# Two-layer trunk of retention and attention with adaptive normalization

A Trainium2 kernel in Tile, and a series of changes to it. Each change is traced through the code, then its result is given.

The kernel runs a retention layer and then an attention layer over 512 rows of width 1024, with modulation and gates computed from `cond`. Activations and weights are split into a high and a low float32r part, so each product is three TensorE matmuls accumulated in PSUM banks of the `pm` and `pa` pools. ScalarE and VectorE evacuate the banks, GpSimd does small powers and scalings, and SP loads weights through the two-slot `raw`, `whi` and `wlo` tags. `go` runs the projection units one by one and, after each, runs the side work that `at` has queued for that count. Tile orders readers behind writers and slot reuse behind release, and `tc.keep_in_program_order` pins each chosen DMA or dot behind an instruction that the code writes earlier for its own engine.

## The inputs

The reference program's inputs, by name, type and shape:

~~~text
x: float32 [1, 512, 1024]
c: float32 [1, 1024]
positions: int32 [1, 512]
norm_g: float32 [2, 1024]
ada_w: float32 [2, 1024, 3072]
ada_b: float32 [2, 3072]
ret_w_in: float32 [1, 1024, 6144]
ret_gn_g: float32 [1, 2048]
ret_w_out: float32 [1, 2048, 1024]
att_w_in: float32 [1, 1024, 8192]
att_q_g: float32 [1, 128]
att_k_g: float32 [1, 128]
att_rel_bias: float32 [1, 16, 257]
att_w_out: float32 [1, 2048, 1024]
~~~

## The kernel

This version passes the check below.

~~~python
import math
from contextlib import ExitStack
import numpy as np
import concourse.bass as bass
import concourse.tile as tile
from concourse import mybir
from concourse.masks import make_identity
from concourse._compat import with_exitstack
F32 = mybir.dt.float32
F32R = mybir.dt.float32r
I32 = mybir.dt.int32
AF = mybir.ActivationFunctionType
ALU = mybir.AluOpType
P = 128
S = 512
D = 1024
NT = S // P
NK = D // P
W2 = 2 * D
RH = 4
AH = 16
EPS = 1e-6
NEG = -1e30
MAGIC = 12582912.0
def _two_pi_parts():
    c1 = math.floor(2 * math.pi * 2**9) / 2**9
    r = 2 * math.pi - c1
    c2 = math.floor(r * 2**21) / 2**21
    return c1, c2, r - c2
def f32(ap):
    return ap.bitcast(F32)
@with_exitstack
def hybrid_trunk_kernel(
    ctx: ExitStack,
    tc: tile.TileContext,
    x: bass.AP,
    c_row: bass.AP,
    positions: bass.AP,
    norm_t: bass.AP,
    ada_t: bass.AP,
    ada_bt: bass.AP,
    ret_w_in: bass.AP,
    ret_gn_t: bass.AP,
    ret_w_out: bass.AP,
    att_w_in: bass.AP,
    att_qg_t: bass.AP,
    att_kg_t: bass.AP,
    att_bias: bass.AP,
    att_w_out: bass.AP,
    inv_freq: bass.AP,
    decay: bass.AP,
    out: bass.AP,
):
    nc = tc.nc
    PS = bass.MemoryType.PSUM
    cp = ctx.enter_context(tc.tile_pool(name="cp", bufs=1))
    hp = ctx.enter_context(tc.tile_pool(name="hp", bufs=1))
    wp = ctx.enter_context(tc.tile_pool(name="wp", bufs=2))
    np_ = ctx.enter_context(tc.tile_pool(name="np", bufs=4))
    sp = ctx.enter_context(tc.tile_pool(name="sp", bufs=4))
    pm = ctx.enter_context(tc.tile_pool(name="pm", bufs=4, space=PS))
    pa = ctx.enter_context(tc.tile_pool(name="pa", bufs=4, space=PS))
    cond = cp.tile([P, D], F32, name="cond")
    xs = [cp.tile([P, D], F32, name=f"x_{t}") for t in range(NT)]
    for t in range(NT):
        nc.sync.dma_start(xs[t], x[t * P : (t + 1) * P, :])
        if t == 2:
            nc.sync.dma_start(cond, c_row.broadcast_to([P, D]))
    ng = cp.tile([P, 2, NK], F32, name="ng")
    nc.gpsimd.dma_start(ng, norm_t)
    bt = cp.tile([P, 2, 24], F32, name="bt")
    nc.gpsimd.dma_start(bt, ada_bt)
    gn = cp.tile([P, 16], F32, name="gn")
    nc.gpsimd.dma_start(gn, ret_gn_t)
    qg = cp.tile([P, 1], F32, name="qg")
    nc.gpsimd.dma_start(qg, att_qg_t)
    kg = cp.tile([P, 1], F32, name="kg")
    nc.gpsimd.dma_start(kg, att_kg_t)
    ident = cp.tile([P, P], F32, name="ident")
    make_identity(nc, ident)
    ones = cp.tile([P, P], F32, name="ones")
    nc.vector.memset(ones, 1.0)
    ones_r = cp.tile([P, P], F32R, name="ones_r")
    nc.vector.tensor_copy(ones_r, ones)
    mhalf = cp.tile([P, 32], F32, name="mhalf")
    nc.gpsimd.memset(mhalf, -0.5)
    tick = cp.tile([P, 8], F32, name="tick")
    nc.vector.memset(tick, 0.0)
    with tc.high_priority():
        nc.scalar.activation(tick, tick, AF.Silu)
    nc.scalar.activation(cond, cond, AF.Silu)
    kq = cp.tile([P, 1], F32, name="kq")
    nc.vector.tensor_scalar(kq, qg, kg, float(P**-0.5), ALU.mult, ALU.mult)
    hT = {}
    def new_h(layer):
        hT["h"] = hp.tile([P, NK, S], F32R, tag="hTh", name=f"hTh_{layer}")
        hT["l"] = hp.tile([P, NK, S], F32R, tag="hTl", name=f"hTl_{layer}")
    mod = cp.tile([P, 2, 24], F32, name="mod")
    gs = cp.tile([P, 2, NK], F32, name="gs")
    sh = cp.tile([P, 2, NK], F32, name="sh")
    gates = [cp.tile([P, D], F32, name=f"gate_{i}") for i in range(2)]
    def rstd_of(ss, n, w):
        ms = sp.tile([P, w], F32, tag="ms", name="ms")
        nc.gpsimd.tensor_scalar(ms, ss, 1.0 / n, EPS, ALU.mult, ALU.add)
        rs = sp.tile([P, w], F32, tag="rs", name="rs")
        nc.gpsimd.tensor_tensor(rs, ms, mhalf[:, :w], ALU.pow)
        return rs
    def ada_dot(raw, layer, block):
        return nc.vector.tensor_tensor_reduce(
            raw, raw, cond, 1.0, 0.0, ALU.mult, ALU.add, mod[:, layer, block : block + 1]
        )
    def ada_finish(layer, b0, n):
        m, b = mod[:, layer, b0 : b0 + n], bt[:, layer, b0 : b0 + n]
        if b0 < NK:
            nc.vector.tensor_tensor(sh[:, layer, b0 : b0 + n], m, b, ALU.add)
            return
        nc.vector.tensor_tensor(m, m, b, ALU.add)
        if b0 < 2 * NK:
            g0 = b0 - NK
            nc.vector.scalar_tensor_tensor(
                gs[:, layer, g0 : g0 + n], m, 1.0, ng[:, layer, g0 : g0 + n], ALU.add, ALU.mult
            )
            return
        ps = pa.tile([P, n, P], F32, tag="pa", name=f"gp_{layer}_{b0}")
        for j in range(n):
            diag = np_.tile([P, P], F32, tag="diag", name=f"diag_{layer}_{b0 + j}", bufs=2)
            nc.vector.tensor_scalar(diag, ident, m[:, j : j + 1], None, ALU.mult)
            nc.tensor.matmul(ps[:, j, :], ones, diag, start=True, stop=True)
        g0 = (b0 - 2 * NK) * P
        nc.scalar.activation(
            gates[layer][:, g0 : g0 + n * P], ps.rearrange("p a b -> p (a b)"), AF.Copy
        )
    def column_sums(blocks, name):
        n = len(blocks)
        ps = pa.tile([P, n, P], F32, tag="pa", name=name)
        for j, a in enumerate(blocks):
            nc.tensor.transpose(ps[:, j, :], a, ident)
        sums = sp.tile([P, n], F32, tag=f"sums{n}", name=f"sums_{name}")
        nc.vector.tensor_reduce(sums, ps, mybir.AxisListType.X, ALU.add)
        return sums
    def norm_rows(t, tag, vector=False):
        xn, ss = [], sp.tile([P, 2], F32, tag="ss", name=f"ss_{tag}_{t}")
        for half in range(2):
            xh = np_.tile([P, 512], F32, tag="p", name=f"xn_{tag}_{t}_{half}", bufs=6)
            src = xs[t][:, half * 512 : (half + 1) * 512]
            if vector:
                nc.vector.tensor_tensor_reduce(
                    xh, src, src, 1.0, 0.0, ALU.mult, ALU.add, ss[:, half : half + 1]
                )
            else:
                nc.scalar.activation(xh, src, AF.Square, accum_out=ss[:, half : half + 1])
            xn.append(xh)
        s1 = sp.tile([P, 16], F32, tag="s1", name=f"s1_{tag}_{t}")
        nc.vector.tensor_tensor(s1[:, 0:1], ss[:, 0:1], ss[:, 1:2], ALU.add)
        rs = rstd_of(s1[:, 0:1], D, 1)
        for half in range(2):
            src = xs[t][:, half * 512 : (half + 1) * 512]
            nc.vector.tensor_scalar(xn[half], src, rs, None, ALU.mult)
        return xn
    def norm_tile(layer, t):
        xn = norm_rows(t, layer)
        tsl = slice(t * P, (t + 1) * P)
        for half in range(2):
            ps = pa.tile([P, 4, P], F32, tag="pa", name=f"hp_{layer}_{t}_{half}")
            for k in range(4):
                nc.tensor.transpose(ps[:, k, :], xn[half][:, k * P : (k + 1) * P], ident)
            h = np_.tile([P, 4, P], F32, tag="nat", name=f"h_{layer}_{t}_{half}")
            for k in range(4):
                kt = half * 4 + k
                g1, s1 = gs[:, layer, kt : kt + 1], sh[:, layer, kt : kt + 1]
                if half == 0:
                    nc.vector.tensor_scalar(h[:, k, :], ps[:, k, :], g1, s1, ALU.mult, ALU.add)
                else:
                    nc.scalar.activation(h[:, k, :], ps[:, k, :], AF.Identity, bias=s1, scale=g1)
            ksl = slice(half * 4, half * 4 + 4)
            nc.scalar.activation(hT["h"][:, ksl, tsl], h, AF.Copy)
            nc.vector.tensor_tensor(hT["l"][:, ksl, tsl], h, f32(hT["h"][:, ksl, tsl]), ALU.subtract)
    def load(parts, name, width=512, scale=None, w=None, k0=0, k1=4, pinned=False):
        if w is None:
            w = (
                wp.tile([P, 4, 512], F32, tag="raw", name=f"raw_{name}"),
                wp.tile([P, 4, 512], F32R, tag="whi", name=f"whi_{name}"),
                wp.tile([P, 4, 512], F32R, tag="wlo", name=f"wlo_{name}"),
            )
        raw, hi, lo = w
        for dst, src in parts:
            dma = nc.sync.dma_start(
                raw[:, k0:k1, dst], src[k0 * P : k1 * P].rearrange("(k p) n -> p k n", p=P)
            )
            if pinned:
                tc.keep_in_program_order(dma)
        raw, hi, lo = (a[:, k0:k1, :width] for a in w)
        if scale is not None:
            nc.gpsimd.tensor_tensor(
                raw, raw, scale.unsqueeze(1).broadcast_to([P, k1 - k0, width]), ALU.mult
            )
        nc.scalar.activation(hi, raw, AF.Copy)
        nc.vector.tensor_tensor(lo, raw, f32(hi), ALU.subtract)
        return w
    def nat_mm(ps, ah, al, tsl, w, kt0, first, last, ks=range(4)):
        _, wh, wl = w
        for k in ks:
            a_h, a_l = ah(kt0 + k)[:, tsl], al(kt0 + k)[:, tsl]
            nc.tensor.matmul(ps, a_h, wh[:, k, :], start=first and k == 0, stop=False)
            nc.tensor.matmul(ps, a_h, wl[:, k, :], start=False, stop=False)
            nc.tensor.matmul(ps, a_l, wh[:, k, :], start=False, stop=last and k == 3)
    def tr_mm(ps, csl, w, kt0, first, last, ks=range(4)):
        _, wh, wl = w
        for k in ks:
            h, l = hT["h"][:, kt0 + k, :], hT["l"][:, kt0 + k, :]
            nc.tensor.matmul(ps, wh[:, k, csl], h, start=first and k == 0, stop=False)
            nc.tensor.matmul(ps, wh[:, k, csl], l, start=False, stop=False)
            nc.tensor.matmul(ps, wl[:, k, csl], h, start=False, stop=last and k == 3)
    hh = lambda kt: hT["h"][:, kt, :]
    hl = lambda kt: hT["l"][:, kt, :]
    class Chunk:
        def __init__(self, name, w_in, cols, transposed, evac, pool=pm, tag="pm"):
            self.name, self.w_in, self.cols, self.evac = name, w_in, cols, evac
            self.transposed, self.pool, self.tag = transposed, pool, tag
            self.width = sum(d.stop - d.start for d, _ in cols)
            self.n = self.width // P if transposed else 4
            self.ps = []
        def load(self, half, ks=range(4), parts=None):
            rows = slice(half * 512, (half + 1) * 512)
            self.w = load(
                [(d, self.w_in[rows, c0 : c0 + d.stop - d.start]) for d, c0 in self.cols],
                f"{self.name}_{half}", self.width, w=self.w if ks[0] else parts,
                k0=ks[0], k1=ks[-1] + 1, pinned=self.name == "rqk0_2",
            )
        def unit(self, half, u, ks=range(4)):
            if half == 0 and ks[0] == 0:
                self.ps.append(
                    self.pool.tile([P, 512], F32, tag=self.tag, name=f"pm_{self.name}_{u}")
                )
            sl = slice(u * P, (u + 1) * P)
            if self.transposed:
                tr_mm(self.ps[u], sl, self.w, half * 4, half == 0, half == 1, ks)
            else:
                nat_mm(self.ps[u], hh, hl, sl, self.w, half * 4, half == 0, half == 1, ks)
            if half == 1 and ks[-1] == 3:
                self.evac(u, self.ps[u])
        def units(self, halves=(0, 1), loaded=False):
            for half in halves:
                for u in range(self.n):
                    def one(half=half, u=u):
                        if u == 0 and not loaded:
                            self.load(half)
                        self.unit(half, u)
                    yield one
    now = [0]
    later = {}
    def at(u, fn, *args):
        later.setdefault(max(u, now[0]), []).append((fn, args))
    def go(units):
        for one in units:
            one()
            now[0] += 1
            for u in sorted(later):
                if u <= now[0]:
                    for fn, args in later.pop(u):
                        fn(*args)
    ALLC = slice(0, 512)
    def split(hi, lo, src):
        part = nc.scalar.activation(hi, src, AF.Copy)
        nc.vector.tensor_tensor(lo, src, f32(hi), ALU.subtract)
        return part
    def out_proj(name, w_out, row0, ys, gate, store=None, t_outer=False, done=None, rstd=None):
        ws = [None, None]
        def unit(half, t):
            csl = slice(half * 512, (half + 1) * 512)
            if ws[half] is None:
                ws[half] = load(
                    [(ALLC, w_out[row0 : row0 + 512, csl])], f"{name}_{half}", scale=gate[:, csl],
                )
            yh, yl = ys()
            pool, tag = (pm, "pm") if store is None or t < 2 else (pa, "pa")
            ps = pool.tile([P, 512], F32, tag=tag, name=f"po_{name}_{half}_{t}")
            nat_mm(ps, lambda k: yh[k], lambda k: yl[k], slice(t * P, (t + 1) * P), ws[half], 0, True, True)
            if rstd is None:
                nc.vector.tensor_tensor(xs[t][:, csl], ps, xs[t][:, csl], ALU.add)
            else:
                rs = rstd()[:, t : t + 1]
                nc.vector.scalar_tensor_tensor(
                    xs[t][:, csl], ps, rs, xs[t][:, csl], ALU.mult, ALU.add
                )
            if half == 1 and done is not None:
                done(t)
            if store is not None:
                nc.scalar.dma_start(store[t * P : (t + 1) * P, csl], xs[t][:, csl])
        order = [(h, t) for t in range(NT) for h in range(2)]
        if not t_outer:
            order.sort()
        for h, t in order:
            yield lambda h=h, t=t: unit(h, t)
    new_h(0)
    h256 = slice(0, 256)
    first = [
        Chunk("rv0", ret_w_in, [(ALLC, 2 * D)], False, None),
        Chunk("rqk0_0", ret_w_in, [(h256, 0)], True, None, pa, "pa"),
    ]
    with tc.tile_pool(name="st", bufs=1) as st:
        xT = st.tile([P, NK, S], F32, name="xT")
        wv = [[wp.tile([P, 4, 512], F32R, tag=a, name=f"{a}_rv0_{z}") for a in ("whi", "wlo")] for z in range(2)]
        wq = [[st.tile([P, 4, 256], F32R, name=f"{a}_rqk0_0_{z}") for a in ("whi", "wlo")] for z in range(2)]
        bt1 = st.tile([P, NK], F32, name="bt1")
        nc.gpsimd.tensor_scalar(bt1, bt[:, 0, NK : 2 * NK], 1.0, None, ALU.add)
        for t in range(NT):
            xn = norm_rows(t, 0, t % 2 == 1)
            for half in range(2):
                ps = pa.tile([P, 4, P], F32, tag="pa", name=f"hp_0_{t}_{half}")
                for k in range(4):
                    nc.tensor.transpose(ps[:, k, :], xn[half][:, k * P : (k + 1) * P], ident)
                nc.scalar.activation(
                    xT[:, half * 4 : half * 4 + 4, t * P : (t + 1) * P], ps, AF.Copy
                )
        rows = ada_t[0, : 2 * D].rearrange("(g q p) k -> q p g k", g=2, q=NK)
        def prepare(kt):
            raw = st.tile([P, 2, D], F32, tag="ada", name=f"ada_0_{kt}", bufs=4)
            tc.keep_in_program_order(nc.sync.dma_start(raw, rows[kt]))
            rw = st.tile([P, 768], F32, tag="rw", name=f"rw_{kt}", bufs=4)
            ksl = slice(kt * P, (kt + 1) * P)
            nc.sync.dma_start(rw[:, :512], ret_w_in[ksl, 2 * D : 2 * D + 512])
            nc.sync.dma_start(rw[:, 512:], ret_w_in[ksl, 0:256])
            ada_dot(raw[:, 1, :], 0, NK + kt)
            g1, s1 = gs[:, 0, kt : kt + 1], sh[:, 0, kt : kt + 1]
            nc.vector.scalar_tensor_tensor(
                g1, mod[:, 0, NK + kt : NK + kt + 1], bt1[:, kt : kt + 1], ng[:, 0, kt : kt + 1],
                ALU.add, ALU.mult,
            )
            ada_dot(raw[:, 0, :], 0, kt)
            nc.gpsimd.tensor_tensor(s1, mod[:, 0, kt : kt + 1], bt[:, 0, kt : kt + 1], ALU.add)
            half, k = divmod(kt, 4)
            for (hi, lo), src in ((wv[half], rw[:, :512]), (wq[half], rw[:, 512:])):
                split(hi[:, k, :], lo[:, k, :], src)
            h = np_.tile([P, S], F32, tag="nat", name=f"h_0_{kt}")
            nc.scalar.activation(h, xT[:, kt, :], AF.Identity, bias=s1, scale=g1)
            split(hT["h"][:, kt, :], hT["l"][:, kt, :], h)
        def products(kt):
            for ch, w in zip(first, (wv, wq)):
                ch.w = (None, *w[kt // 4])
                for u in range(ch.n):
                    ch.unit(kt // 4, u, range(kt % 4, kt % 4 + 1))
        prepare(0)
        for kt in range(NK - 1):
            prepare(kt + 1)
            products(kt)
    offs = (0, 512, 896, 1152)
    def probabilities(pool):
        pth = pool.tile([P, 1408], F32R, name="pth")
        ptl = pool.tile([P, 1408], F32R, name="ptl")
        zero = pool.tile([P, P], F32, name="zero")
        nc.gpsimd.memset(zero, 0.0)
        for pp in (pth, ptl):
            nc.vector.tensor_copy(pp[:, 1152:1280], zero)
        return pth, ptl
    with ExitStack() as l0:
        rp = l0.enter_context(tc.tile_pool(name="rp", bufs=1))
        pth, ptl = probabilities(rp)
        cos = rp.tile([P, S], F32, name="cos")
        sin = rp.tile([P, S], F32, name="sin")
        def rope_tables():
            posi = np_.tile([P, S], I32, tag="nat", name="posi")
            nc.gpsimd.dma_start(posi, positions.broadcast_to([P, S]))
            tiny = rp.tile([P, 64], F32, name="tiny")
            ifr, hpi = tiny[:, 0:1], tiny[:, 1:2]
            nc.gpsimd.dma_start(ifr, inv_freq)
            nc.gpsimd.memset(hpi, math.pi / 2)
            posf = np_.tile([P, S], F32, tag="nat", name="posf")
            nc.vector.tensor_copy(posf, posi)
            ang = np_.tile([P, S], F32, tag="nat", name="ang")
            nc.vector.tensor_scalar(ang, posf, ifr, None, ALU.mult)
            c1, c2, c3 = _two_pi_parts()
            n1 = np_.tile([P, S], F32, tag="nat", name="n1")
            n2 = np_.tile([P, S], F32, tag="nat", name="n2")
            step = 2.0**11
            nc.vector.tensor_scalar(n1, ang, 1.0 / (2 * math.pi * step), MAGIC, ALU.mult, ALU.add)
            nc.vector.tensor_scalar(n1, n1, MAGIC, None, ALU.subtract)
            for c in (c1, c2):
                nc.vector.scalar_tensor_tensor(ang, n1, -c * step, ang, ALU.mult, ALU.add)
            nc.vector.tensor_scalar(n2, ang, 1.0 / (2 * math.pi), MAGIC, ALU.mult, ALU.add)
            nc.vector.tensor_scalar(n2, n2, MAGIC, None, ALU.subtract)
            for c in (c1, c2, c3):
                nc.vector.scalar_tensor_tensor(ang, n2, -c, ang, ALU.mult, ALU.add)
            nc.vector.scalar_tensor_tensor(ang, n1, -c3 * step, ang, ALU.mult, ALU.add)
            pi = float(np.nextafter(np.float32(math.pi), np.float32(0)))
            nc.vector.tensor_scalar(ang, ang, pi, -pi, ALU.min, ALU.max)
            nc.scalar.activation(sin, ang, AF.Sin)
            nc.vector.scalar_tensor_tensor(n1, ang, -1.0, ang, ALU.mult, ALU.max)
            nc.scalar.activation(cos, n1, AF.Sin, bias=hpi, scale=-1.0)
        qk, vv, gg, pt, yy = {}, {}, {}, {}, {}
        def qk_evac(n, first=0):
            held = {}
            def evac(u, ps):
                u += first
                held[u] = ps
                if u % 2 == 0:
                    return
                which = "q" if u == 1 else "k"
                t1, t2 = held[u - 1], held[u]
                prod = []
                for a, b in ((t1, cos), (t2, sin), (t1, sin), (t2, cos)):
                    m = np_.tile([P, S], F32, tag="nat", name=f"rt_{n}_{u}_{len(prod)}")
                    nc.vector.tensor_tensor(m, a, b, ALU.mult)
                    prod.append(m)
                for d, (m0, m1, op) in enumerate(
                    ((prod[0], prod[1], ALU.subtract), (prod[2], prod[3], ALU.add))
                ):
                    nc.vector.tensor_tensor(m0, m0, m1, op)
                    hi = rp.tile([P, S], F32R, tag=f"{which}h", name=f"{which}h_{n}_{d}", bufs=2)
                    lo = rp.tile([P, S], F32R, tag=f"{which}l", name=f"{which}l_{n}_{d}", bufs=2)
                    split(hi, lo, m0)
                    qk[n, which, d] = (hi, lo)
            return evac
        def do_qk(n):
            cols = [(slice(0, 256), n * 256), (slice(256, 512), D + n * 256)]
            return Chunk(f"rqk{n}", ret_w_in, cols, True, qk_evac(n)).units()
        def v_evac(n):
            def evac(t, ps):
                if t == 0:
                    vv[n] = [rp.tile([P, NT, 512], F32R, tag=a, name=f"{a}_{n}") for a in ("vh", "vl")]
                hi, lo = (a[:, t, :] for a in vv[n])
                split(hi, lo, ps)
                vv[n, t] = (hi, lo)
            return evac
        def do_v(n):
            return Chunk(f"rv{n}", ret_w_in, [(ALLC, 2 * D + n * 512)], False, v_evac(n)).units()
        def do_g(n):
            def evac(t, ps):
                g = rp.tile([P, 512], F32, tag="g", name=f"g_{n}_{t}", bufs=4)
                nc.scalar.activation(g, ps, AF.Silu)
                gg[n, t] = g
            return Chunk(f"rg{n}", ret_w_in, [(ALLC, 2 * D + W2 + n * 512)], True, evac).units()
        def decays(n):
            dec = rp.tile([P, S], F32, tag="dec", name=f"dec_{n}")
            nc.gpsimd.dma_start(dec, bass.AP(decay.tensor, n * 1280 + 127, [[576, 2], [-1, 64], [1, S]]))
            nc.gpsimd.memset(dec[64:128, 0:64], 0.0)
            pt[n] = dec
        def scores(n, j):
            dec = pt[n]
            w = S - j * P
            w0 = max(w, 256)
            ps = pa.tile([P, 512], F32, tag="pa", name=f"st_{n}_{j}")
            i = 0
            for d in range(2):
                (qh, ql), (kh, kl) = qk[n, "q", d], qk[n, "k", d]
                ksl = slice(j * P, (j + 1) * P)
                for a, b in ((kh, qh), (kh, ql), (kl, qh)):
                    nc.tensor.matmul(
                        ps[:, :w0], a[:, ksl], b[:, S - w0 :], start=i == 0, stop=i == 5
                    )
                    i += 1
            pf = np_.tile([P, 512], F32, tag="nat", name=f"pf_{n}_{j}")
            nc.vector.tensor_tensor(pf[:, :w], ps[:, w0 - w : w0], dec[:, :w], ALU.mult)
            d0 = offs[j] + (P if j == 3 else 0)
            split(pth[:, d0 : d0 + w], ptl[:, d0 : d0 + w], pf[:, :w])
        rstd = {}
        def mix(n, f):
            ps = pa.tile([P, 512], F32, tag="pa", name=f"ro_{n}_{f}")
            fsl = slice(f * P, (f + 1) * P)
            for j in range(NT):
                w = max(S - j * P, 256)
                vh, vl = vv[n, j]
                psl = slice(offs[j], offs[j] + w)
                for z, (a, b) in enumerate(((vh, pth), (vh, ptl), (vl, pth))):
                    nc.tensor.matmul(
                        ps[:, S - w :], a[:, fsl], b[:, psl],
                        start=j == 0 and z == 0, stop=j == 3 and z == 2,
                    )
            if f == 0:
                rstd[n] = rp.tile([P, S], F32, tag="sq", name=f"sq_{n}")
                nc.scalar.activation(rstd[n], ps, AF.Square)
            else:
                sq = np_.tile([P, S], F32, tag="p", name=f"sq_{n}_{f}", bufs=6)
                nc.scalar.activation(sq, ps, AF.Square)
                nc.gpsimd.tensor_tensor(rstd[n], rstd[n], sq, ALU.add)
            y = np_.tile([P, S], F32, tag="p", name=f"y_{n}_{f}", bufs=6)
            nc.vector.tensor_tensor(y, ps, gg[n, f], ALU.mult)
            a, b = ("yh", "yl") if n < 3 else (("qh", "ql"), ("kh", "kl"))[f % 2]
            hi = rp.tile([P, S], F32R, tag=a, name=f"yh_{n}_{f}", bufs=4 if n < 3 else 2)
            lo = rp.tile([P, S], F32R, tag=b, name=f"yl_{n}_{f}", bufs=4 if n < 3 else 2)
            g1 = gn[:, n * 4 + f : n * 4 + f + 1]
            nc.scalar.activation(hi, y, AF.Copy, scale=g1)
            nc.vector.scalar_tensor_tensor(lo, y, g1, f32(hi), ALU.mult, ALU.subtract)
            yy.setdefault(n, ([], []))
            yy[n][0].append(hi)
            yy[n][1].append(lo)
        def norm_y(n):
            ps = column_sums([rstd[n][:, t * P : (t + 1) * P] for t in range(NT)], f"ss_{n}")
            ms = sp.tile([P, NT], F32, tag="ms4", name=f"ms_{n}")
            nc.vector.tensor_scalar(ms, ps, 1.0 / 512, EPS, ALU.mult, ALU.add)
            rs = rp.tile([P, NT], F32, tag="rs", name=f"rs_{n}", bufs=4)
            nc.gpsimd.tensor_tensor(rs, ms, mhalf[:, :NT], ALU.pow)
            rstd[n] = rs
        def hang_scores(n, u):
            at(u - 2, decays, n)
            for j in range(NT):
                at(u + j, scores, n, j)
        def hang_mix(n, u):
            for t in range(NT):
                at(u + t, mix, n, t)
            at(u + 4, norm_y, n)
        def outp(n, **kw):
            return out_proj(f"r{n}", ret_w_out, n * 512, lambda: yy[n], gates[0], rstd=lambda: rstd[n], **kw)
        def side_load(layer, block):
            raw = np_.tile([P, D], F32, tag="ada", name=f"ada_{layer}_{block}", bufs=2)
            tc.keep_in_program_order(
                nc.sync.dma_start(raw, ada_t[layer, block * P : (block + 1) * P, :])
            )
            held[layer, block] = raw
        def side_dot(layer, block):
            tc.keep_in_program_order(ada_dot(held.pop((layer, block)), layer, block))
            if block % 4 == 3:
                ada_finish(layer, block - 3, 4)
        held = {}
        blocks = [(0, 16 + b) for b in range(8)]
        blocks += [(1, b) for b in (*range(8, 16), *range(8), *range(16, 24))]
        for z, (layer, block) in enumerate(blocks):
            u = 5 + 3 * z // 2 if z < 8 else 20 + (z - 8) * 7 // 2
            at(max(u - 4, 0), side_load, layer, block)
            at(u, side_dot, layer, block)
        rope_tables()
        for ch, ev in zip(first, (v_evac(0), qk_evac(0))):
            ch.evac = ev
        products(NK - 1)
        go(Chunk("rqk0_2", ret_w_in, [(h256, D)], True, qk_evac(0, 2)).units())
        hang_scores(0, now[0] + 2)
        for n in range(RH):
            if n:
                go(do_qk(n))
                hang_scores(n, now[0] + 3)
                if n < 3:
                    go(outp(n - 1))
                go(do_v(n))
            u = now[0]
            hang_mix(n, u + 6)
            go(do_g(n))
        go(outp(2))
        def qk_cols(b):
            return [(slice(0, 256), b * 256), (slice(256, 512), W2 + b * 256)]
        def done(t):
            at(now[0] + 1, norm_tile, 1, t)
        new_h(1)
        early = Chunk("aqk0", att_w_in, qk_cols(0), False, None)
        early.load(0, parts=(
            wp.tile([P, 4, 512], F32, tag="raw", name="raw_aqk0_0"),
            rp.tile([P, 4, 512], F32R, tag="vh", name="whi_aqk0_0"),
            rp.tile([P, 4, 512], F32R, tag="vl", name="wlo_aqk0_0"),
        ))
        go(outp(3, t_outer=True, done=done))
        go(early.units((0,), True))
    with ExitStack() as l1:
        ap = l1.enter_context(tc.tile_pool(name="ap", bufs=1))
        pth, ptl = probabilities(ap)
        QB = 2
        qT, kT, vv, gg, yy = {}, {}, {}, {}, {}
        def do_qk(b, begun=None):
            nat = []
            def evac(t, ps):
                ss = sp.tile([P, 4], F32, tag="ss4", name=f"qss_{b}_{t}")
                qn = np_.tile([P, 4, P], F32, tag="p", name=f"qn_{b}_{t}", bufs=6)
                ps4 = ps.rearrange("p (a d) -> p a d", d=P)
                for a in range(4):
                    nc.scalar.activation(
                        qn[:, a, :], ps4[:, a, :], AF.Square, accum_out=ss[:, a : a + 1]
                    )
                rs = rstd_of(ss, P, 4)
                nc.vector.tensor_tensor(
                    qn, ps4, rs.unsqueeze(2).broadcast_to([P, 4, P]), ALU.mult
                )
                nat.append(qn)
            def turn(a):
                ps = pa.tile([P, 512], F32, tag="pa", name=f"qt_{b}_{a}")
                for t in range(NT):
                    nc.tensor.transpose(ps[:, t * P : (t + 1) * P], nat[t][:, a, :], ident)
                w = "q" if a < 2 else "k"
                hi = ap.tile([P, S], F32R, tag=f"{w}h", name=f"{w}h_{b}_{a}", bufs=QB)
                lo = ap.tile([P, S], F32R, tag=f"{w}l", name=f"{w}l_{b}_{a}", bufs=QB)
                if a < 2:
                    split(hi, lo, ps)
                    qT[2 * b + a] = (hi, lo)
                else:
                    nc.scalar.activation(hi, ps, AF.Copy, scale=kq)
                    nc.vector.scalar_tensor_tensor(lo, ps, kq, f32(hi), ALU.mult, ALU.subtract)
                    kT[2 * b + a - 2] = (hi, lo)
            for i, a in enumerate((0, 2, 1, 3)):
                at(now[0] + (6 if begun else 10) + i // 2, turn, a)
            if begun:
                begun.evac = evac
                return begun.units((1,))
            return Chunk(f"aqk{b}", att_w_in, qk_cols(b), False, evac).units()
        def do_v(g):
            def evac(t, ps):
                hi = ap.tile([P, 512], F32R, tag="vh", name=f"vh_{g}_{t}", bufs=4)
                lo = ap.tile([P, 512], F32R, tag="vl", name=f"vl_{g}_{t}", bufs=4)
                split(hi, lo, ps)
                vv[g, t] = (hi, lo)
            return Chunk(f"av{g}", att_w_in, [(ALLC, 2 * W2 + g * 512)], False, evac).units()
        def do_g(g):
            def evac(u, ps):
                th = np_.tile([P, S], F32, tag="nat", name=f"th_{g}_{u}")
                nc.scalar.activation(th, ps, AF.Tanh, scale=0.5)
                sg = ap.tile([P, S], F32, tag="g", name=f"sg_{g}_{u}", bufs=4)
                nc.vector.scalar_tensor_tensor(sg, th, 1.0, ps, ALU.add, ALU.mult)
                gg[4 * g + u] = sg
            return Chunk(f"ag{g}", att_w_in, [(ALLC, 3 * W2 + g * 512)], True, evac).units()
        brs, pns, ay = {}, {}, {}
        def bias(h):
            br = ap.tile([P, S], F32, tag="br", name=f"br_{h}", bufs=2)
            nc.gpsimd.dma_start(br, bass.AP(att_bias.tensor, h * 1280 + 127, [[576, 2], [-1, 64], [1, S]]))
            nc.gpsimd.memset(br[0:64, 448:512], NEG)
            brs[h] = br
        def softmax(h, i):
            br = brs[h]
            (qh, ql), (kh, kl) = qT[h], kT[h]
            w = (i + 1) * P
            w0 = max(w, 256)
            qsl = slice(i * P, (i + 1) * P)
            ps = pa.tile([P, 512], F32, tag="pa", name=f"as_{h}_{i}")
            for z, (a, b) in enumerate(((qh, kh), (qh, kl), (ql, kh))):
                nc.tensor.matmul(ps[:, :w0], a[:, qsl], b[:, :w0], start=z == 0, stop=z == 2)
            p = np_.tile([P, S], F32, tag="p", name=f"p_{h}_{i}", bufs=6)
            mx = sp.tile([P, 1], F32, tag="mx", name=f"mx_{h}_{i}")
            nc.vector.tensor_tensor_reduce(
                p[:, :w], ps[:, :w], br[:, S - w :], 1.0, -3.0e38, ALU.add, ALU.max, mx
            )
            nm = sp.tile([P, 1], F32, tag="nm", name=f"nm_{h}_{i}")
            nc.vector.tensor_scalar(nm, mx, -1.0, None, ALU.mult)
            sm = sp.tile([P, 1], F32, tag="sm", name=f"sm_{h}_{i}")
            nc.scalar.activation(p[:, :w], p[:, :w], AF.Exp, bias=nm, accum_out=sm)
            ri = sp.tile([P, 1], F32, tag="ri", name=f"ri_{h}_{i}")
            nc.vector.reciprocal(ri, sm)
            nc.vector.tensor_scalar(p[:, :w], p[:, :w], ri, None, ALU.mult)
            pns[h, i] = p
        def turn(h, js):
            ps = pa.tile([P, 512], F32, tag="pa", name=f"pt_{h}_{js[0]}")
            o = 0
            for j in js:
                for i in range(j, NT):
                    nc.tensor.transpose(
                        ps[:, o : o + P], pns[h, i][:, j * P : (j + 1) * P], ident
                    )
                    o += P
            o = 0
            for j in js:
                w = S - j * P
                d0 = offs[j] + (P if j == 3 else 0)
                split(pth[:, d0 : d0 + w], ptl[:, d0 : d0 + w], ps[:, o : o + w])
                o += w
        def mix(h):
            g, u = divmod(h, 4)
            ps = pa.tile([P, 512], F32, tag="pa", name=f"ao_{h}")
            dsl = slice(u * P, (u + 1) * P)
            for j in range(NT):
                w = max(S - j * P, 256)
                vh, vl = vv[g, j]
                psl = slice(offs[j], offs[j] + w)
                for z, (a, b) in enumerate(((vh, pth), (vh, ptl), (vl, pth))):
                    nc.tensor.matmul(
                        ps[:, S - w :], a[:, dsl], b[:, psl],
                        start=j == 0 and z == 0, stop=j == 3 and z == 2,
                    )
            y = np_.tile([P, S], F32, tag="nat", name=f"ay_{h}")
            nc.vector.scalar_tensor_tensor(y, ps, 0.5, gg[h], ALU.mult, ALU.mult)
            ay[h] = y
        def finish(h):
            g, u = divmod(h, 4)
            if g < 3:
                hi = ap.tile([P, S], F32R, tag="yh", name=f"yh_{h}", bufs=4)
                lo = ap.tile([P, S], F32R, tag="yl", name=f"yl_{h}", bufs=4)
            else:
                if not last_y:
                    last_y["h"] = hp.tile([P, NK, S], F32R, tag="hTh", name="yh_last")
                    last_y["l"] = hp.tile([P, NK, S], F32R, tag="hTl", name="yl_last")
                hi, lo = last_y["h"][:, u, :], last_y["l"][:, u, :]
            split(hi, lo, ay[h])
            yy[h] = (hi, lo)
        def hang(h, a, b, c, d=0):
            at(a - 3, bias, h)
            for i in range(NT):
                at(a + i // 2, softmax, h, i)
            for i, js in enumerate(((0,), (1,), (2, 3))):
                at(b + (i + 1) // 2, turn, h, js)
            at(c, mix, h)
            at(max(c, d), finish, h)
        def outp(g):
            hs = range(4 * g, 4 * g + 4)
            return out_proj(
                f"a{g}", att_w_out, g * 512, lambda: ([yy[h][0] for h in hs], [yy[h][1] for h in hs]),
                gates[1], out if g == 3 else None, g == 3,
            )
        last_y = {}
        go(do_qk(0, early))
        go(do_g(0))
        for n in range(4):
            u = now[0] + 8
            d = u + 8 if n == 3 else 0
            hang(4 * n, u - 5, u - 1, u + 2, d)
            hang(4 * n + 1, u + 2, u + 5, u + 8, d)
            if n < 3:
                hang(4 * n + 2, u + 11, u + 14, u + 17)
                hang(4 * n + 3, u + 16, u + 18, u + 23)
            else:
                hang(4 * n + 2, u + 11, u + 12, u + 14)
                hang(4 * n + 3, u + 12, u + 14, u + 16)
            go(do_v(n))
            go(do_qk(2 * n + 1))
            if n < 3:
                go(do_qk(2 * n + 2))
                go(do_g(n + 1))
                if n < 2:
                    go(outp(n))
            else:
                go(outp(2))
                go(outp(3))
_INS = [
    "x", "c_row", "positions", "norm_t", "ada_t", "ada_bt", "ret_w_in", "ret_gn_t", "ret_w_out",
    "att_w_in", "att_qg_t", "att_kg_t", "att_bias", "att_w_out", "inv_freq", "decay",
]
def _constants():
    inv = np.array([int(v, 16) for v in _INV_FREQ_HEX.split()], dtype=np.uint32).view(np.float32)
    dist = np.abs(np.arange(640) - 127).astype(np.float64)
    rows = []
    for h in range(RH):
        lg = np.log(np.float32(1.0 - 2.0 ** (-5.0 - h)))
        rows.append(np.exp(np.float64(lg) * dist) * 256.0**-0.5)
    return inv.reshape(P, 1), np.tile(np.stack(rows).astype(np.float32), (1, 2))
_INV_FREQ_HEX = """
3f800000 3f6e39f8 3f5dafd7 3f4e4bad 3f3ff911 3f32a506 3f263de0 3f1ab32b 3f0ff59a 3f05f6ef 3ef953cf 3ee8045f
3ed7e89b 3ec8eb24 3ebaf81b 3eadfcff 3ea1e89b 3e96aaea 3e8c3504 3e827909 3e72d423 3e61f835 3e5247ed 3e43ae7c
3e361887 3e297409 3e1db040 3e12bd91 3e088d77 3dfe24e0 3dec7fd6 3ddc1466 3dcccccd 3dbe94c6 3db15978 3da50956
3d99940d 3d8eea6b 3d84fe4d 3d778513 3d6655c2 3d5657e4 3d47763f 3d399d19 3d2cba15 3d20bc1d 3d159348 3d0b30cc
3d0186e3 3cf11177 3ce054d2 3cd0c1a8 3cc2434f 3cb4c691 3ca8398b 3c9c8b97 3c91ad39 3c879008 3c7c4d33 3c6ac8e7
3c5a7bf2 3c4b50b3 3c3d3311 3c301052 3c23d70a 3c187705 3c0de12d 3c040779 3bf5b9b0 3be4aa46 3bd4ca15 3bc6040f
3bb8449c 3bab7983 3b9f91cc 3b947dae 3b8a2e77 3b80967d 3b6f520e 3b5eb47a 3b4f3e38 3b40dac5 3b33770f 3b270153
3b1b690d 3b109edb 3b06946f 3afa78f0 3ae91528 3ad8e673 3ac9d75c 3abbd3ed 3aaec98e 3aa2a6f7 3a975c0e 3a8cd9db
3a83126f 3a73f1a3 3a6301e2 3a533f28 3a44948c 3a36ee9e 3a2a3b44 3a1e69a5 3a136a16 3a092e02 39ff4fac 39ed95e2
39dd1725 39cdbd96 39bf74d7 39b229fa 39a5cb60 399a489e 398f9272 39859aa9 3978a815 39676492 395753e4 394860c1
393a7753 392d8529 39217916 39164324 390bd472 39021f2b 38f22ce2 38e15c91
"""
def kernel(x, c, positions, norm_g, ada_w, ada_b, ret_w_in, ret_gn_g, ret_w_out,
           att_w_in, att_q_g, att_k_g, att_rel_bias, att_w_out):
    import concourse.bacc as _bacc
    from concourse.bass_utils import run_bass_kernel_spmd as _run
    inv, decay = _constants()
    rel = np.asarray(att_rel_bias)[0]
    bias = np.concatenate(
        [np.broadcast_to(rel[:, 256:], (AH, 383)), rel[:, 256:0:-1], rel[:, 0:1]] * 2, axis=1
    )
    ab = np.asarray(ada_b)
    given = {
        "x": np.asarray(x)[0],
        "c_row": np.asarray(c).reshape(1, D),
        "positions": np.asarray(positions),
        "norm_t": np.asarray(norm_g).reshape(2, NK, P).transpose(2, 0, 1),
        "ada_t": np.asarray(ada_w).transpose(0, 2, 1),
        "ada_bt": ab.reshape(2, 24, P).transpose(2, 0, 1),
        "ret_w_in": np.asarray(ret_w_in)[0],
        "ret_gn_t": np.asarray(ret_gn_g).reshape(16, P).T,
        "ret_w_out": np.asarray(ret_w_out)[0],
        "att_w_in": np.asarray(att_w_in)[0],
        "att_qg_t": np.asarray(att_q_g).reshape(P, 1),
        "att_kg_t": np.asarray(att_k_g).reshape(P, 1),
        "att_bias": bias,
        "att_w_out": np.asarray(att_w_out)[0],
        "inv_freq": inv,
        "decay": decay,
    }
    nc = _bacc.Bacc(
        "TRN2", target_bir_lowering=False, num_devices=1, dynamic_dma_scratch_size=4096
    )
    arrays, args = {}, []
    for name in _INS:
        a = np.ascontiguousarray(given[name])
        arrays[f"in_{name}_dram"] = a
        args.append(
            nc.dram_tensor(f"in_{name}_dram", a.shape, mybir.dt.from_np(a.dtype), kind="ExternalInput").ap()
        )
    args.append(nc.dram_tensor("out_0_dram", (S, D), F32, kind="ExternalOutput").ap())
    with tile.TileContext(nc, schedule_with_timeline_sim=True) as tc:
        hybrid_trunk_kernel(tc, *args)
    r = _run(nc, [arrays], core_ids=[0])
    return r.results[0]["out_0_dram"].reshape(1, S, D)
~~~

## The check

Each version is built for the chip and then run in the instruction-level simulator with its race detector on. The run must end, and the outputs must be finite and agree with the reference within bounds. A version can fail by a data race (a PSUM bank conflict among them), a semaphore race, a deadlock, NaN or inf, wrong values, a read of memory that it has not written, or a refusal by the build. The simulator fills memory that was never written with NaN and refuses most reads of bytes that still belong to an earlier tile. Tile gives a tile its slot at its first write; tiles of one tag take their slots in the order in which the code first writes them, while other ready work may be reordered; a deadlock over slots is found when the kernel is built.

## Change 1, to the kernel above

~~~diff
--- before.py
+++ after.py
@@ -82,13 +82,10 @@
     nc.vector.memset(ones, 1.0)
     ones_r = cp.tile([P, P], F32R, name="ones_r")
     nc.vector.tensor_copy(ones_r, ones)
-    mhalf = cp.tile([P, 32], F32, name="mhalf")
+    mhalf = cp.tile([P, 40], F32, name="mhalf")
     nc.gpsimd.memset(mhalf, -0.5)
-    tick = cp.tile([P, 8], F32, name="tick")
-    nc.vector.memset(tick, 0.0)
     with tc.high_priority():
-        nc.scalar.activation(tick, tick, AF.Silu)
-    nc.scalar.activation(cond, cond, AF.Silu)
+        nc.scalar.activation(cond, cond, AF.Silu)
     kq = cp.tile([P, 1], F32, name="kq")
     nc.vector.tensor_scalar(kq, qg, kg, float(P**-0.5), ALU.mult, ALU.mult)
     hT = {}
~~~

The change removes `tick` and its warm-up `Silu`, puts the `Silu` on `cond` under `tc.high_priority()`, and widens `mhalf` to 40 columns. Two things are to be checked: whether the `Silu` on `cond` runs after the `c_row` DMA has filled `cond` and before any `ada_dot` reads it, and whether every `mhalf` column that `rstd_of` and `norm_y` read holds -0.5.

`nc.sync.dma_start(cond, c_row.broadcast_to([P, D]))` stands in the `x` loop at `t == 2`, above the changed `nc.scalar.activation(cond, cond, AF.Silu)`. The activation reads the bytes that the DMA writes, so Tile makes it wait on that DMA's semaphore. The Trainium skill, in "DMA: Bandwidth & Descriptors", says that the full count of 16 means all the data has landed. `tc.high_priority()` changes the place in the scheduler's heap and removes no dependency. Every `ada_dot` comes later in the code and takes `cond` as an input, so it waits for the Silu's write. The order is DMA, Silu, dots.

`nc.gpsimd.memset(mhalf, -0.5)` fills all 40 columns. `rstd_of` reads `mhalf[:, :w]` with `w` of 1 from `norm_rows` and 4 from the attention `evac`, and `norm_y` reads `mhalf[:, :NT]`, four columns. These reads depend on the memset, so columns 0 to 3 hold -0.5 at each of them.

The deleted Silu had `tick` as both its input and its output, so its removal takes no operand from another instruction.

Verdict: it passes the check.

Result: the version passed the check.

## Change 2, to the kernel above

~~~diff
--- before.py
+++ after.py
@@ -515,13 +515,14 @@
         blocks = [(0, 16 + b) for b in range(8)]
         blocks += [(1, b) for b in (*range(8, 16), *range(8), *range(16, 24))]
         for z, (layer, block) in enumerate(blocks):
-            u = 5 + 3 * z // 2 if z < 8 else 20 + (z - 8) * 7 // 2
+            u = 2 + 2 * z if z < 8 else 20 + (z - 8) * 7 // 2
             at(max(u - 4, 0), side_load, layer, block)
             at(u, side_dot, layer, block)
         rope_tables()
         for ch, ev in zip(first, (v_evac(0), qk_evac(0))):
             ch.evac = ev
-        products(NK - 1)
+            for u in range(ch.n):
+                ch.unit(1, u, range(2, 4))
         go(Chunk("rqk0_2", ret_w_in, [(h256, D)], True, qk_evac(0, 2)).units())
         hang_scores(0, now[0] + 2)
         for n in range(RH):
~~~

The change respaces the first eight `side_load`/`side_dot` pairs and replaces `products(NK - 1)` with `ch.unit(1, u, range(2, 4))` calls inside the loop that sets `ch.evac`. Two things are to be checked: whether each `side_dot` reads its `raw` before the two-slot `ada` tag reuses that slot, and whether each contraction tile is accumulated exactly once into each `ch.ps` bank of `first`.

The first eight dots now fall at u = 2, 4, ..., 16 and their loads at 0, 0, 2, 4, ..., 12. `at` appends in loop order, so the list for u = 2 holds the dot of block 16 and then the load of block 18, and the list for 4 holds the dot of 17 and then the load of 19. At most two `raw` tiles are live in code order, and each dot reads its tile before the slot is reused. The `ada` tag holds.

`for kt in range(NK - 1)` runs `products` for `kt` 0 to 6, so half 1 already receives k = 0, 1 and 2. The new `ch.unit(1, u, range(2, 4))` issues k = 2 again and then k = 3, on the same weights. `start=first and k == 0` is false in half 1, and the Trainium skill's PSUM page says that such a matmul adds where the written bit is set.

Each of the four `rv0` and two `rqk0_0` banks receives 27 matmuls for 24, with contraction tile 6 counted twice. `evac` then carries these sums into v and q of head 0, and the output values are wrong.

Verdict: it gives wrong values.

Result: the version gave wrong values.

~~~text
output 0 (1, 512, 1024): relative error 2.689e-01 (under 2e-2 is asked for); farthest at (0, 167, 397): 6.552419185638428 for 1.7645204067230225
~~~

## Change 3, on top of change 1

~~~diff
--- before.py
+++ after.py
@@ -85,7 +85,8 @@
     mhalf = cp.tile([P, 40], F32, name="mhalf")
     nc.gpsimd.memset(mhalf, -0.5)
     with tc.high_priority():
-        nc.scalar.activation(cond, cond, AF.Silu)
+        nc.scalar.activation(mhalf[:, 8:9], mhalf[:, 9:10], AF.Silu)
+    nc.scalar.activation(cond, cond, AF.Silu)
     kq = cp.tile([P, 1], F32, name="kq")
     nc.vector.tensor_scalar(kq, qg, kg, float(P**-0.5), ALU.mult, ALU.mult)
     hT = {}
@@ -172,7 +173,7 @@
             ksl = slice(half * 4, half * 4 + 4)
             nc.scalar.activation(hT["h"][:, ksl, tsl], h, AF.Copy)
             nc.vector.tensor_tensor(hT["l"][:, ksl, tsl], h, f32(hT["h"][:, ksl, tsl]), ALU.subtract)
-    def load(parts, name, width=512, scale=None, w=None, k0=0, k1=4, pinned=False):
+    def load(parts, name, width=512, scale=None, w=None, k0=0, k1=4):
         if w is None:
             w = (
                 wp.tile([P, 4, 512], F32, tag="raw", name=f"raw_{name}"),
@@ -181,11 +182,11 @@
             )
         raw, hi, lo = w
         for dst, src in parts:
-            dma = nc.sync.dma_start(
-                raw[:, k0:k1, dst], src[k0 * P : k1 * P].rearrange("(k p) n -> p k n", p=P)
-            )
-            if pinned:
-                tc.keep_in_program_order(dma)
+            tc.keep_in_program_order(
+                nc.sync.dma_start(
+                    raw[:, k0:k1, dst], src[k0 * P : k1 * P].rearrange("(k p) n -> p k n", p=P)
+                )
+            )
         raw, hi, lo = (a[:, k0:k1, :width] for a in w)
         if scale is not None:
             nc.gpsimd.tensor_tensor(
@@ -222,7 +223,7 @@
             self.w = load(
                 [(d, self.w_in[rows, c0 : c0 + d.stop - d.start]) for d, c0 in self.cols],
                 f"{self.name}_{half}", self.width, w=self.w if ks[0] else parts,
-                k0=ks[0], k1=ks[-1] + 1, pinned=self.name == "rqk0_2",
+                k0=ks[0], k1=ks[-1] + 1,
             )
         def unit(self, half, u, ks=range(4)):
             if half == 0 and ks[0] == 0:
~~~

The change adds a high-priority `Silu` from `mhalf[:, 9:10]` to `mhalf[:, 8:9]`, returns the `cond` `Silu` to normal priority, and pins every DMA in `load`. Two things are to be checked: whether the `mhalf` columns read by `rstd_of` and `norm_y` exclude the overwritten one, and whether the pinned order of `load`, `side_load` and `side_dot` leaves every `raw` slot wait satisfiable.

`nc.gpsimd.memset(mhalf, -0.5)` fills 40 columns, and the new Silu then reads column 9 and writes column 8. `rstd_of` reads `mhalf[:, :w]` with `w` of 1 or 4 and `norm_y` reads `mhalf[:, :NT]`, so every power uses columns 0 to 3. The overwritten column lies outside them.

The `ada` tag of `np_` has two slots. `side_load` of blocks 16, 17 and 18 falls at u = 1, 2 and 4, and `side_dot` of block 16 at 5. Four `rqk0_2` units bring `now[0]` to 4; the next unit, from `do_g(0)`, calls `load` for `rg0` before `now[0]` becomes 5. SP's pinned order is therefore block 18's DMA, then `rg0`'s.

Block 18's DMA needs a slot while blocks 16 and 17 hold both. Block 16's slot is freed by its dot. That pinned dot stays behind the earlier VectorE `nc.vector.tensor_tensor(lo, raw, f32(hi), ALU.subtract)` of `rg0`. The subtract needs `rg0`'s DMA, which is now pinned behind block 18's. The circle closes with two slots held and neither able to be freed.

Verdict: it deadlocks.

Result: the version deadlocked.

~~~text
DeadlockException: Deadlock detected!
Tile ada_0_18_667 (needed by I-668, InstDMACopy from kernel.py::505) is waiting for a slot of tag 'ada' of pool 'np' (bufs=2); all of that tag's slots are held by ada_0_16_602, ada_0_17_617.
Tile dec_1_1158 (needed by I-1159, InstDMACopy from kernel.py::433) is waiting for a slot of tag 'dec' of pool 'rp' (bufs=1); all of that tag's slots are held by dec_0_688.
If the tiles on a line above must be live at the same time, raise bufs= for their tag or give some of them another tag.
  line 777, in kernel: with tile.TileContext(nc, schedule_with_timeline_sim=True) as tc:
~~~
